# A change to a kernel

A Trainium2 kernel in Tile. Each change is traced through the code before it is run; then its result is given, and at the end why.

## The inputs

From the reference program:

~~~python
D_MODEL = 1024
BATCH = 1
SEQ = 1024
DEPTH = 2
DEEPNORM_ALPHA = (2 * DEPTH) ** 0.25
DEEPNORM_BETA = (8 * DEPTH) ** -0.25
LN_EPS = 1e-5
N_EVEN = (DEPTH + 1) // 2
N_ODD = DEPTH // 2
GDN_HEADS = D_MODEL // 256
GDN_KDIM = 128
GDN_VDIM = 128
GDN_W = GDN_HEADS * GDN_VDIM
CONV_K = 4
GDN_CHUNK = 64
S5_W = D_MODEL // 2
S5_GROUP_CH = 16
S5_GROUPS = S5_W // S5_GROUP_CH
S5_STATE = 64
MIX_W = GDN_W + S5_W
IN_AB = 4 * GDN_W + 2 * GDN_HEADS + S5_W
ATTN_HEAD_DIM = 64
ATTN_HEADS = D_MODEL // ATTN_HEAD_DIM
DILATED_CONFIGS = ((128, 1), (512, 4), (2048, 16))
MOE_GROUPS = 4
EXPERTS_PER_GROUP = 8
N_EXPERTS = MOE_GROUPS * EXPERTS_PER_GROUP
EXPERT_FF = D_MODEL // 2
MOE_TOP_K = 2
MOE_BLOCK = 128
kernel_name = "hybrid_gdn_s5_dilated_hmoe_trunk"
~~~

The reference program's inputs, by name, type and shape:

~~~text
x: float32 [1, 1024, 1024]
w_in_ab: float32 [1, 1024, 2568]
conv_qkv: float32 [1, 4, 1536]
gdn_a_log: float32 [1, 4]
gdn_dt_bias: float32 [1, 4]
gdn_norm: float32 [1, 128]
s5_lam_re: float32 [1, 32, 64]
s5_lam_im: float32 [1, 32, 64]
s5_log_dt: float32 [1, 32]
s5_b_re: float32 [1, 32, 64, 16]
s5_b_im: float32 [1, 32, 64, 16]
s5_c_re: float32 [1, 32, 16, 64]
s5_c_im: float32 [1, 32, 16, 64]
s5_d: float32 [1, 512]
s5_w_glu: float32 [1, 512, 512]
w_out_ab: float32 [1, 1024, 1024]
w_qkv_c: float32 [1, 1024, 3072]
w_out_c: float32 [1, 1024, 1024]
ln_mix_g: float32 [2, 1024]
ln_mix_b: float32 [2, 1024]
router_group_w: float32 [2, 1024, 4]
router_group_b: float32 [2, 4]
router_expert_w: float32 [2, 1024, 32]
router_expert_b: float32 [2, 32]
moe_w_gate: float32 [2, 32, 1024, 512]
moe_w_up: float32 [2, 32, 1024, 512]
moe_w_down: float32 [2, 32, 512, 1024]
ln_ffn_g: float32 [2, 1024]
ln_ffn_b: float32 [2, 1024]
~~~

## The kernel

This version passes the check below. Parts that the changes do not touch are left out, as marked.

~~~python
import math
from contextlib import nullcontext
import numpy as np
import concourse.bass as bass
import concourse.tile as tile
from concourse import mybir
from concourse.bass import ds
F32 = mybir.dt.float32
F32R = mybir.dt.float32r
BF16 = mybir.dt.bfloat16
I32 = mybir.dt.int32
AF = mybir.ActivationFunctionType
OP = mybir.AluOpType
# ... lines 14 to 18 left out
KT = 8
NE = 32
# ... lines 21 to 28 left out
BLOCKS = 24
# ... lines 30 to 34 left out
LAT = {"k": 6.9, "norm": 6.96, "dec": 9.17, "lt": 2, "x": 31.32, "t0": 0.9, "a": 0.96, "p": 1.6, "o": 0.43, "kb": 6.9,
       "nw": 0.81, "vn": 0.47, "sq": 1.2, "s": 0.65, "u": 6, "sx": 8.84, "sy": 3.6, "sw": 2}
# ... lines 37 to 44 left out
def _layout():
    j = np.arange(128)[:, None]
    i = np.arange(128)[None, :]
    f = {
        "ident": j == i,
# ... lines 50 to 74 left out
    shared = ("ident", "ones", "pref4", "pref32", "eidx", "tokv", "ridx", "pidx", "half", "keyb")
# ... lines 76 to 97 left out
    }
WAIT = object()
MM = 0.22
def weave(trunk, *streams):
    now, ready = 0.0, {s: 0.0 for s in streams}
    ahead, gate = [], None
    info = mybir.DependencyInfo(mybir.DependencyClass.NoSync, mybir.DependencyReason.DATA)
    while ready:
        for s in [s for s in ready if ready[s] <= now]:
            trunk.last = None
            v = next(s, None)
            if v is None:
                del ready[s]
                break
            if v is not WAIT:
                if trunk.last is not None:
                    if s is not streams[-1]:
                        ahead.append((now, trunk.last))
                    else:
                        while ahead and ahead[0][0] < now - SLACK:
                            gate = ahead.pop(0)[1]
                        if gate is not None:
                            trunk.tc.add_manual_dep(trunk.last, gate.name, info, reason="fills a gap")
                now += v[0]
                ready[s] = now + v[1]
                break
        else:
            now = min(ready[s] for s in ready if ready[s] > now)
class Trunk:
    def __init__(self, tc, I, out):
        self.tc, self.nc, self.I, self.out = tc, tc.nc, I, out
        self.cf = [None, None]
    def pool(self, name, bufs=1, psum=False, side=None):
        kw = {"space": PSUM} if psum else {}
        if side:
            kw["side"] = side
        return self.tc.tile_pool(name=name, bufs=bufs, reuse_waits="tile", **kw)
    def dram(self, name, shape, dt=F32):
        return self.nc.dram_tensor(name, shape, dt, kind="Internal").ap()
    def mm(self, *args, **kw):
        self.last = self.nc.tensor.matmul(*args, **kw).ins
    def tr(self, *args):
        self.last = self.nc.tensor.transpose(*args).ins
    def bank(self, name, tag):
        return self.ps.tile([128, 512], F32, name=name, tag=tag, bufs=self.banks[tag])
    def consts(self, i, p):
        self.cf[i] = p.tile([128, CF_AT["all"][i]], F32, name=f"cf{i}")
        self.nc.sync.dma_start(self.cf[i], self.I[f"cf{i}"])
    def c(self, k):
        i, o, n = CF_AT[k]
        return self.cf[i][:, o:o + n]
    def bcast_rows(self, tl, src, n):
        return self.nc.sync.dma_start(tl, bass.AP(tensor=src.tensor, offset=src.offset, ap=[[0, 128], [1, n]]))
    def row_stats(self, wk, r):
        nc = self.nc
        st = wk.tile([128, 2, 6], F32, name="ln_st", tag="ln_st", bufs=3)
        for a in range(2):
            nc.vector.bn_stats(st[:, a], r[:, a * 512:(a + 1) * 512])
        mv = wk.tile([128, 9], F32, name="ln_mv", tag="ln_mv", bufs=3)
        nc.vector.bn_aggr(mv[:, 0:2], st.rearrange("p a b -> p (a b)"))
        nc.vector.tensor_scalar(mv[:, 2:3], mv[:, 1:2], LN_EPS, None, op0=OP.add)
        nc.vector.tensor_scalar(mv[:, 8:9], mv[:, 0:1], -1.0, None, op0=OP.mult)
        self.rsqrt(mv[:, 2:3], mv[:, 3:8])
        return mv
    def rsqrt(self, v, w):
        self.nc.scalar.activation(w[:, 0:1], v, AF.Sqrt)
        self.newton(v, w)
    def newton(self, v, w):
        nc = self.nc
        s, r, q, n, o = (w[:, i:i + 1] for i in range(5))
        nc.vector.reciprocal(r, s)
        nc.vector.scalar_tensor_tensor(q, r, v, r, op0=OP.mult, op1=OP.mult)
        nc.vector.tensor_scalar(n, q, -0.5, 1.5, op0=OP.mult, op1=OP.add)
        nc.vector.tensor_mul(o, r, n)
    def layer_norm(self, r, mv, g, b):
        nc = self.nc
        last = nc.scalar.activation(r, r, AF.Identity, bias=mv[:, 8:9])
        nc.vector.scalar_tensor_tensor(r, r, mv[:, 7:8], g, op0=OP.mult, op1=OP.mult)
        return last, nc.vector.tensor_tensor(r, r, b, op=OP.add)
    def router_weights(self, l, wk, wp, ps):
# ... lines 178 to 183 stand in the diff
        rb = wp.tile([128, 36], F32, name="orb", bufs=1)
        self.bcast_rows(rb, self.I["rb"][l], 36)
        sw = wp.tile([128, 2, 36], F32, name="osw", bufs=1)
        for i, w in ((1, wb), (0, wr)):
            nc.vector.tensor_tensor(w, wr, gb[:, i, :, None].to_broadcast([128, KT, 36]), op=OP.mult)
            nc.vector.tensor_reduce(sw[:, i], w.rearrange("p k n -> p n k"), axis=AX.X, op=OP.add)
        p = ps.tile([128, 512], F32, name="lgW", tag="m")
        nc.tensor.matmul(p[:, :72], self.ones, sw.rearrange("p i n -> p (i n)"), start=True, stop=True)
# ... lines 192 to 204 stand in the diff
    def route(self, t0, t1, R, lg, first, wk, ps):
        nc = self.nc
        n = t1 - t0
        ts = slice(t0, t1)
        i = [0]
        if t0 == 0:
            R["pt"] = ps.tile([128, 512], F32, name="ptab", tag="ptab", bufs=1)
        def T(shape, dt=F32):
            i[0] += 1
            return wk.tile([128, 4, *shape], dt, name=f"rt{i[0]}", tag=f"rt{i[0]}", bufs=1)[:, :n]
        def bc(ap, w):
            return ap[:, :, None].to_broadcast([128, n, w])
        def top(src, m, pref, out, op):
            w = src.shape[2]
            nc.vector.tensor_reduce(m, src, axis=AX.X, op=OP.max)
            eq, mx = T([w]), T([])
            if n == 1:
                nc.vector.scalar_tensor_tensor(eq[:, 0], src[:, 0], m, self.c(pref), op0=OP.is_equal, op1=OP.mult)
            else:
                nc.vector.tensor_tensor(eq, src, bc(m, w), op=OP.is_equal)
                nc.vector.tensor_tensor(eq, eq, self.c(pref)[:, None, :].to_broadcast([128, n, w]), op=OP.mult)
            nc.vector.tensor_reduce(mx, eq, axis=AX.X, op=OP.max)
            nc.vector.tensor_tensor(out, eq, bc(mx, w), op=op)
        M = [R["M"][:, k, ts] for k in range(2)]
        others, el = T([4]), T([NE])
        top(lg[:, ts, 0:4], R["max"][:, 0, ts], "pref4", others, OP.not_equal)
        nc.vector.scalar_tensor_tensor(
            el.rearrange("p t (g e) -> p t g e", g=4), others[:, :, :, None].to_broadcast([128, n, 4, 8]), -1e30,
            lg[:, ts, 4:36].rearrange("p t (g e) -> p t g e", g=4), op0=OP.mult, op1=OP.add)
        top(el, R["max"][:, 1, ts], "pref32", M[0], OP.is_equal)
        nc.vector.scalar_tensor_tensor(el, M[0], -3e38, el, op0=OP.mult, op1=OP.add)
        top(el, R["max"][:, 2, ts], "pref32", M[1], OP.is_equal)
        Mb = T([NE], BF16)
        nc.vector.tensor_tensor(Mb, M[0], M[1], op=OP.add)
        pr = ps.tile([128, 512], F32, name="rank", tag="rank", bufs=1)
        terms = [(0, self.triu, Mb)]
        if t0:
            terms.append((0, self.onesb, R["acc"][:, None, :].to_broadcast([128, n, NE])))
        for j in range(n - 1):
            terms.append((j + 1, self.onesb, Mb[:, j:j + 1].to_broadcast([128, n - 1 - j, NE])))
        for q, (j, w, x) in enumerate(terms):
            nc.tensor.matmul(pr[:, j * NE:n * NE], w, x, start=(q == 0), stop=(q == len(terms) - 1))
        vals = T([2, 2, NE], BF16)
        tokv = self.c("tokv").rearrange("p (a t k) -> p a t k", a=2, k=2)
        for k in range(2):
            for part in range(2):
                nc.vector.tensor_tensor(vals[:, :, k, part], M[k],
                                        tokv[:, part, ts, k:k + 1].to_broadcast([128, n, NE]), op=OP.mult)
        rank = pr[:, :n * NE].rearrange("p (t e) -> p t e", e=NE)
        for k in range(2):
            pk = T([NE])
            rk = R["rk"][:, k, ts]
            if n == 1:
                nc.vector.tensor_tensor_reduce(out=pk[:, 0], in0=rank[:, 0], in1=M[k][:, 0], scale=1.0, scalar=0.0,
                                               op0=OP.mult, op1=OP.add, accum_out=rk)
            else:
                nc.vector.tensor_tensor(pk, rank, M[k], op=OP.mult)
                nc.vector.tensor_reduce(rk, pk, axis=AX.X, op=OP.add)
# ... lines 263 to 269 stand in the diff
                                     stop=(t1 == NT and k + part == 2))
        if t1 < NT:
            a = wk.tile([128, NE], BF16, name="acc", tag=f"acc{t0}", bufs=1)
            acc = T([NE])[:, 0]
            nc.vector.tensor_reduce(acc, Mb.rearrange("p t e -> p e t"), axis=AX.X, op=OP.add)
            if t0:
                nc.vector.tensor_tensor(a, acc, R["acc"], op=OP.add)
            else:
                nc.vector.tensor_copy(a, acc)
            R["acc"] = a
            return
        assert n == 1
        cnt = pr[:, 256:256 + NE]
        nc.tensor.matmul(cnt, self.onesb, R["acc"], start=True, stop=False)
        nc.tensor.matmul(cnt, self.onesb, Mb[:, 0], start=False, stop=True)
        none = T([NE])[:, 0]
        nc.vector.tensor_scalar(none, cnt, self.c("pidx"), float(BIG), op0=OP.is_le, op1=OP.mult)
        fx = slice(0, FIXED)
        nc.vector.tensor_tensor(first[:, 0, fx], pt[:, fx], none[:, fx], op=OP.add)
        R["end"] = nc.vector.tensor_scalar(first[:, 1, fx], first[:, 0, fx], 1, None, op0=OP.logical_shift_right)
        nc.vector.tensor_tensor(R["tab"], pt, none, op=OP.add)
        nc.vector.tensor_copy(R["cnt"], cnt)
    def sort(self, ov, first, small, order, wk, ps):
        nc = self.nc
        w = wk.tile([NE, 256], F32, name="osort", tag="ovw", bufs=1)
        key, hot, tmp, tab = w[:, 0:32], w[:, 32:64], w[:, 64:96], w[:, 128:256]
        kp, rank = w[:, 96:97], w[:, 97:98]
        ident = self.ident[:NE, :NE]
        nc.vector.scalar_tensor_tensor(key, ov[:NE, 0], float(NE), self.c("keyb")[:NE], op0=OP.mult, op1=OP.add)
        nc.vector.tensor_tensor(tmp, key, ident, op=OP.mult)
        nc.vector.tensor_reduce(kp, tmp, axis=AX.X, op=OP.add)
        nc.vector.tensor_scalar(tmp, key, kp, None, op0=OP.is_gt)
        nc.vector.tensor_reduce(rank, tmp, axis=AX.X, op=OP.add)
        nc.vector.tensor_scalar(hot, self.c("ridx")[:NE, :NE], rank, None, op0=OP.is_equal)
        p = ps.tile([128, 512], F32, name="soP", tag="m")
        nc.tensor.transpose(p[:NE, :128], ov[:, 2], self.ident)
        nc.vector.tensor_copy(tab, p[:NE, :128])
        p = ps.tile([128, 512], F32, name="soQ", tag="m")
        nc.tensor.matmul(p[0:1, 64:96], self.c("pidx")[:NE], hot, start=True, stop=True)
        nc.tensor.matmul(p[:, 96:128], rank.to_broadcast([NE, 128]), ident, start=True, stop=True)
        nc.tensor.matmul(p[:, 0:NE], tab, hot, start=True, stop=True)
        for a in range(2):
            nc.tensor.matmul(p[64 * a:64 * a + 64, NE:2 * NE], tab[:, 0:64], hot, start=True, stop=True)
        nc.vector.tensor_copy(order, p[0:1, 64:96])
        nc.vector.tensor_copy(ov[:, 1], p[:, 96:128])
        lg = slice(FIXED, LARGE)
        nc.vector.tensor_copy(first[:, 0, lg], p[:, lg])
        nc.vector.tensor_scalar(first[:, 1, lg], first[:, 0, lg], 1, None, op0=OP.logical_shift_right)
        d = p[:, NE + LARGE:2 * NE]
        h = SMALL // 2
        for a in range(2):
            r = slice(64 * a, 64 * a + 64)
            nc.vector.tensor_copy(small[r, SMALL:], d[r, a * h:a * h + h])
        nc.vector.tensor_scalar(small[:, SMALL:], small[:, SMALL:], 1, None, op0=OP.logical_shift_right)
        nc.vector.tensor_scalar(small[:, :SMALL], d, 2.0, self.c("half")[:, 0:1], op0=OP.mult, op1=OP.add)
    def gates(self, R, lg, gate, place, wk):
        nc = self.nc
        def T(name, shape):
            return wk.tile([128, NT, *shape], F32, name=name, bufs=1)
        mg, m1, m2 = (R["max"][:, i] for i in range(3))
        sh, pg, e2, den = T("gsh", [4]), T("gpg", []), T("ge2", []), T("gden", [])
        nc.vector.tensor_tensor(sh, lg[:, :, 0:4], mg[:, :, None].to_broadcast([128, NT, 4]), op=OP.subtract)
        nc.scalar.activation(sh, sh, AF.Exp)
        nc.vector.tensor_reduce(pg, sh, axis=AX.X, op=OP.add)
        nc.vector.reciprocal(pg, pg)
        nc.vector.tensor_sub(e2, m2, m1)
        nc.scalar.activation(e2, e2, AF.Exp)
        nc.vector.tensor_scalar(den, e2, 1.0, None, op0=OP.add)
        nc.vector.reciprocal(den, den)
        nc.vector.tensor_mul(gate[:, :, 0], pg, den)
        nc.vector.tensor_mul(gate[:, :, 1], gate[:, :, 0], e2)
        ef = T("gef", [])
        for k in range(2):
            M = R["M"][:, k]
            nc.vector.tensor_tensor(M, M, self.c("eidx")[:, None, :].to_broadcast([128, NT, NE]), op=OP.mult)
            nc.vector.tensor_reduce(ef, M, axis=AX.X, op=OP.add)
            nc.vector.scalar_tensor_tensor(ef, R["rk"][:, k], float(NE), ef, op0=OP.mult, op1=OP.add)
            nc.vector.tensor_copy(place[:, :, k], ef)
    def table(self, l, place):
        nc = self.nc
# ... lines 350 to 367 left out
    def split(self, src, hi, lo, eng=None):
        nc = self.nc
        nc.scalar.activation(hi, src, AF.Copy)
# ... lines 371 to 388 left out
    def weights(self, src):
# ... lines 390 to 395 left out
        W = []
        for c in range(2):
# ... lines 398 to 402 left out
            with after(nc.scalar):
                self.last_hi = nc.scalar.activation(hi, r[:, h], AF.Copy)
# ... lines 405 to 412 left out
    def transposed(self, xg, a, ps):
        px = ps.tile([128, 512], F32, name="px", tag="m")
        for k in range(4):
            self.nc.tensor.transpose(px[:, k * 128:(k + 1) * 128], xg[:, (4 * a + k) * 128:(4 * a + k + 1) * 128],
                                     self.ident)
        return px.rearrange("p (k t) -> p k t", k=4)
    def large(self, hd, yd, xg, gi, si, wsrc, wk, ps, before=False, behind=False):
# ... lines 420 to 429 left out
        W = []
# ... lines 431 to 447 left out
        for f in range(4):
            nc.tensor.transpose(ph[:, f * 128:(f + 1) * 128], hdn[:, f * 128:(f + 1) * 128], self.ident)
        hh = wk.tile([128, 4, 128], F32R, name="hh", tag="hh", bufs=1)
        hl = wk.tile([128, 4, 128], F32R, name="hl", tag="hl", bufs=1)
        W = self.weights(wsrc(4)) if behind else []
# ... lines 453 to 465 left out
        nc.scalar.activation(ot[:, 0:512], po[0], AF.Copy)
# ... lines 467 to 470 left out
    def small(self, hd, yd, xg, gi, si, wsrc, X, held, wk, ps):
        nc = self.nc
        if not X:
            self.gather(hd, xg, gi)
            x = wk.tile([128, KT, 2, 64], F32, name="xs", tag="xh")
            for a in range(2):
# ... lines 477 to 480 left out
                else:
                    nc.scalar.activation(o, px, AF.Copy)
# ... lines 483 to 489 left out
        W = [self.raw_weights(wsrc(q)) for q in range(6)] if held == 1 else []
# ... lines 491 to 506 left out
        for f in range(2):
            nc.tensor.transpose(ph[:, f * 128:(f + 1) * 128], hdn[:, f * 128:(f + 1) * 128], self.ident)
        hs = wk.tile([128, 2, 2, 64], F32, name="hs", tag="hh", bufs=1)
        nc.vector.tensor_copy(hs.rearrange("p f a t -> p (f a t)"), ph[:, 0:256])
        W = W[4:]
# ... lines 512 to 522 left out
        if held is not None:
            E = self.held["E"]
            a, v = self.ends[held]
            with self.tc.issue_after(a.ins) if a else nullcontext():
                nc.scalar.activation(E[held][sides[0]], po[sides[0]], AF.Copy)
# ... lines 528 to 532 left out
        with self.tc.issue_after(self.last_hi.ins):
            nc.scalar.activation(ot, po, AF.Copy)
# ... lines 535 to 541 left out
        wk.tile([128, D], F32, name="ot", tag="ot", bufs=1)
# ... lines 543 to 659 left out
    def overflow(self, ov, over, wk, ps):
# ... lines 661 to 664 left out
        cnt, rank = ov[:BLOCKS, 0], ov[:BLOCKS, 1]
        idx = self.c("pidx")[:BLOCKS]
        nc.vector.tensor_scalar(cap, rank, float(LARGE) - 0.5, None, op0=OP.is_lt)
# ... lines 668 to 685 left out
        for i in range(2):
            nc.tensor.matmul(p[0:1, i * BLOCKS:(i + 1) * BLOCKS], f[:, i:i + 1], self.ident[:BLOCKS, :BLOCKS],
# ... lines 688 to 693 left out
    def row_tile(self, t, hd, a, scale):
        ld = self.nc.sync.dma_start(a, hd[t * 128:(t + 1) * 128, :])
        if scale:
            self.last_a = self.nc.scalar.activation(a, a, AF.Copy, scale=ALPHA)
# ... lines 698 to 708 left out
    def combine(self, l, hd, yd, gate, rows, hot, diag, wk, ps, nx, done):
# ... lines 710 to 730 left out
        def rest(t):
            ST[t] = wk.tile([128, 10], F32, name="fst", tag="fst", bufs=3)
            if t >= H and not l:
                nc.scalar.activation(A[t], A[t], AF.Copy, scale=ALPHA)
                self.gated(t, A[t], Y[t], gate, ST[t])
        def norm(t):
            a, st, y = A[t], ST[t], Y[t]
            if l:
# ... lines 739 to 741 left out
                for h in halves:
                    if pe:
                        nc.tensor.matmul(p[:, h], self.ident if t < H else al, a[:, h], start=True, stop=False)
# ... lines 745 to 751 left out
                if pe:
                    nc.scalar.activation(a, p, AF.Copy, accum_out=st[:, 0:1])
# ... lines 754 to 763 left out
            if l and t < PEH:
                nc.scalar.activation(st[:, 1:2], st[:, 0:1], AF.Copy, scale=-1.0 / D)
# ... lines 766 to 814 left out
    def next_x(self, t, o, h1d, xTh, xTl, ps):
# ... lines 816 to 818 left out
        for q in range(2):
            pt = ps.tile([128, 512], F32, name="ct", tag="ct", bufs=3)
            for k in range(4):
                kk = 4 * q + k
                nc.tensor.transpose(pt[:, k * 128:(k + 1) * 128], o[:, kk * 128:(kk + 1) * 128], self.ident)
            self.split(pt.rearrange("p (k t) -> p k t", k=4), xTh[:, 4 * q:4 * q + 4, ts],
                       xTl[:, 4 * q:4 * q + 4, ts])
    def out_weights(self, k, raw, wp, eng=None):
        hi = wp.tile([128, D], F32R, name=f"ohi{k}")
        lo = wp.tile([128, D], F32R, name=f"olo{k}")
# ... lines 829 to 839 left out
    def out_stage(self, l, ytd, W, last, po, first_ps, xd, hd, gate, first, place, ov, rp, wk, wp,
                  part):
        nc = self.nc
        g = wp.tile([128, D], F32, name="og", bufs=1)
        b = wp.tile([128, D], F32, name="ob", bufs=1)
        lg = rp.tile([128, NT, 36], F32, name="lg")
        ps = None
# ... lines 847 to 849 left out
        for t in range(NT):
# ... lines 851 to 878 left out
            if t == 0:
                wr = self.router_weights(l, wk, wp, ps)
            mv = self.row_stats(wk, r)
            rT = wk.tile([128, KT, 128], F32, name="orT", tag="orT", bufs=1)
            for q in range(2):
                pt = ps.tile([128, 512], F32, name="opt", tag="m")
                for k in range(4):
                    kk = 4 * q + k
                    nc.tensor.transpose(pt[:, k * 128:(k + 1) * 128], r[:, kk * 128:(kk + 1) * 128], self.ident)
                nc.scalar.activation(rT[:, 4 * q:4 * q + 4], pt.rearrange("p (k t) -> p k t", k=4), AF.Copy)
            self.logits(t, rT, mv, wr, lg, wk, ps)
# ... lines 890 to 897 left out
    def project_weights(self, src, wp):
        nc = self.nc
        W = []
        for q in range(2):
            r = wp.tile([128, 512], F32, name="praw", tag="praw")
            nc.sync.dma_start(r, src[:, q * 512:(q + 1) * 512])
            hi = wp.tile([128, 512], F32R, name="phi", tag="phi")
            lo = wp.tile([128, 512], F32R, name="plo", tag="plo")
# ... lines 906 to 925 left out
    def value_parts(self, V, vp, a):
# ... lines 927 to 930 left out
        for c in range(2):
            self.last_a = nc.scalar.activation(hi[:, c], r[:, c], AF.Copy)
            self.last_v = nc.vector.tensor_tensor(lo[:, c], r[:, c], hi[:, c].bitcast(F32), op=OP.subtract)
        return hi, lo
    def values(self, t, W, xTh, xTl, V, ps):
# ... lines 936 to 943 left out
        def out():
            nc.scalar.activation(V[:, t, 0:512], p[0], AF.Copy)
            nc.vector.tensor_copy(V[:, t, 512:1024], p[1])
        return out
    def attention(self, xTh, xTl, xp, V, ytd, ps, wp):
        nc = self.nc
        self.banks = {"pj": 2}
        ps.tile([128, D], F32, name="s", tag="s")
        am = wp.tile([128, 1024], F32, name="amask", bufs=1)
# ... lines 953 to 956 left out
        with self.pool("at", 2) as ap, self.tc.manual_schedule(engines={mybir.EngineType.PE}):
# ... lines 958 to 979 left out
            def transposed(u):
# ... lines 981 to 983 left out
                for j0 in range(0, i + 1, 4):
                    j1 = min(j0 + 4, i + 1)
                    pp = ps.tile([128, 512], F32, name="pp", tag="pp", bufs=2)
                    for j in range(j0, j1):
                        nc.tensor.transpose(pp[:, (j - j0) * 128:(j - j0 + 1) * 128],
                                            sm[:, j * 128:(j + 1) * 128], self.ident)
                    v = pp[:, :(j1 - j0) * 128].rearrange("p (j q) -> p j q", q=128)
                    if j0 == 0:
                        nc.scalar.activation(pt[:, j0:j1], v, AF.Copy)
# ... lines 993 to 997 left out
            def out(u):
# ... lines 999 to 1010 left out
                nc.scalar.activation(yts[pr][:, ts], po[:, :128], AF.Copy)
# ... lines 1012 to 1014 left out
            def fillers():
                yield from self.qk(pairs, xTh, xTl, ap, wp)
# ... lines 1017 to 1056 left out
    def qk(self, pairs, xTh, xTl, ap, wp):
        nc = self.nc
        lo_half, hi_half = slice(0, 64), slice(64, 128)
        def load(n, q):
            r = wp.tile([128, 256], F32, name="praw", tag="praw")
            nc.sync.dma_start(r, self.I["wqk"][n // 2, n % 2][:, q * 256:(q + 1) * 256])
            hi = wp.tile([128, 256], F32R, name="phi", tag="phi", bufs=4)
            lo = wp.tile([128, 256], F32R, name="plo", tag="plo", bufs=4)
            nc.scalar.activation(hi, r, AF.Copy)
            nc.gpsimd.tensor_tensor(lo, r, hi.bitcast(F32), op=OP.subtract)
            return hi, lo
        W = [load(0, q) for q in range(4)]
        for n in range(16):
# ... lines 1070 to 1073 left out
            for c in range(2):
# ... lines 1075 to 1088 left out
                for a, (h, g) in enumerate(((lo_half, hi_half), (hi_half, lo_half))):
                    if n % 2 == 0:
                        nc.scalar.activation(QS[a][h, cs], p[h], AF.Copy, scale=0.125)
# ... lines 1092 to 1094 left out
                    for o in (h, g):
                        nc.scalar.activation(KH[a][o, cs], p[h], AF.Copy)
# ... lines 1097 to 1101 left out
    def gdn_gates(self, xTh, xTl, wk, gk):
# ... lines 1103 to 1112 left out
        for a in range(2):
# ... lines 1114 to 1119 left out
            nc.scalar.activation(baT[:, h], p[:16], AF.Copy)
        p2 = self.bank("ba_t", "m")
        for c in range(8):
            self.tr(p2[:, c * 16:(c + 1) * 16], baT[:, c * 128:(c + 1) * 128], self.ident[:16, :16])
# ... lines 1124 to 1176 left out
    def gdn_project(self, i, W, xTh, xTl, wk, out):
# ... lines 1178 to 1180 left out
        def conv(a, p):
            acc = wk.tile([128, 512], F32, name="acc", tag="acc")
            nc.scalar.activation(acc, p, AF.Copy, scale=cw[:, 3:4])
# ... lines 1184 to 1195 left out
    def gdn_in(self, h, H, gk):
# ... lines 1197 to 1231 left out
        for c0, cs in halves:
# ... lines 1233 to 1243 left out
            for c in range(4):
                self.tr(pb[:, c * 128:(c + 1) * 128],
                                    bnk[:, c0 + c:c0 + c + 1].to_broadcast([128, 128]), self.ident)
# ... lines 1247 to 1277 left out
    def gdn_inverse(self, H, gk):
# ... lines 1279 to 1290 left out
        for c0, cs in halves:
            p = M("t0")
            for c in range(4):
                self.tr(p[:, c * 128:(c + 1) * 128], TT[:, c0 + c], self.ident)
            nc.scalar.activation(tt[:, cs], v4(p), AF.Copy)
# ... lines 1296 to 1328 left out
    def gdn_out(self, h, H, ytd, gk, done, gated):
# ... lines 1330 to 1341 left out
        for c0, cs in halves:
            pk = M("pk")
            for c in range(4):
                self.tr(pk[:, c * 128:(c + 1) * 128], kq[:, c0 + c, 0:128], self.ident)
# ... lines 1346 to 1348 left out
            for c in range(4):
                self.tr(pv[:, c * 128:(c + 1) * 128], vT[:, (c0 + c) * 128:(c0 + c + 1) * 128], self.ident)
# ... lines 1351 to 1354 left out
        for c0, cs in halves:
# ... lines 1356 to 1358 left out
            nc.scalar.activation(nw[:, cs], v4(pw), AF.Copy)
# ... lines 1360 to 1362 left out
        for c in range(8):
# ... lines 1364 to 1383 left out
            nc.scalar.activation(oT[:, c], po[:, :128], AF.Copy)
# ... lines 1385 to 1388 left out
        for c0, cs in halves:
            pn = M("opn")
            self.mm(pn, self.c("mean"), sq[:, cs].rearrange("p c i -> p (c i)"), start=True, stop=False)
            for c in range(4):
                self.mm(pn[:, c * 128:(c + 1) * 128], ssq[:, c0 + c:c0 + c + 1].to_broadcast([128, 128]),
                                 self.ident, start=False, stop=(c == 3))
# ... lines 1395 to 1442 left out
        mul, sub, add = nc.vector.tensor_mul, nc.vector.tensor_sub, nc.vector.tensor_add
# ... lines 1444 to 1530 left out
    def s5_u(self, u, W, xTh, xTl, udr, wk):
        nc = self.nc
        def put(a, p):
            uP = wk.tile([128, 8, 64], F32, name="uP", tag="acc")
            nc.scalar.activation(uP, p.rearrange("p (c r) -> p r c", r=8), AF.Copy)
# ... lines 1536 to 1547 left out
    def s5_pair(self, g0, u, y, toep, bk):
# ... lines 1549 to 1567 left out
        t, W = T("t"), T("W")
        gtt(lay(W), rev(self.P[0]), bc(self.BA), op=OP.mult)
        gtt(lay(t), rev(self.P[1]), bc(self.BB), op=OP.mult)
        gtt(W, W, t, op=OP.add)
        ps = self.bank("s5w", "s")
        for g in range(2):
            self.tr(ps[:, g * 128:(g + 1) * 128], W[:, g], self.ident)
# ... lines 1575 to 1577 left out
        nc.scalar.activation(W1, pw, AF.Copy)
        nc.scalar.activation(W2[:, :, 0:64], pw[:, :, 64:128], AF.Copy)
        nc.scalar.activation(W2[:, :, 64:128], pw[:, :, 0:64], AF.Copy, scale=-1.0)
# ... lines 1581 to 1620 left out
        py = self.bank("s5y", "s")
# ... lines 1622 to 1626 left out
        nc.scalar.activation(y, v2(py), AF.Copy)
        yield 1.3, LAT['sw']
# ... lines 1629 to 1663 left out
    def mixer0(self, ytd, p):
        nc = self.nc
        udr, ydr = self.dram("udr", [512, 8, 128]), self.dram("ydr", [512, 8, 128])
        def pool(name, bufs=1, **kw):
# ... lines 1668 to 1670 left out
        self.ps = pool("ps0", space=PSUM)
# ... lines 1672 to 1681 left out
        wp = pool("wp", 2)
        wk = pool("wk", 2)
# ... lines 1684 to 1689 left out
        W0 = self.project_weights(win[4], wp)
# ... lines 1691 to 1742 left out
        def project(op, h):
# ... lines 1744 to 1752 left out
            W = W0 if i == 4 else self.project_weights(win[i], wp)
            yield from self.gdn_project(i, W, xTh, xTl, wk, lambda a: t[:, 4 * a:4 * a + 4, o:o + 128])
        def fill():
            left = FILL.split()
            while left:
# ... lines 1758 to 1767 left out
                if op == "U":
                    yield from self.s5_u(n, self.project_weights(win[16 + n], wp), xTh, xTl, udr, wk)
# ... lines 1770 to 1772 left out
            for q in (wk, wp, xp):
# ... lines 1774 to 1842 left out
    def run(self):
        nc, I = self.nc, self.I
        with self.pool("c") as p:
            self.consts(0, p)
            self.ident, self.ones = self.c("ident"), self.c("ones")
# ... lines 1848 to 1862 left out
            for l in range(2):
# ... lines 1864 to 1866 left out
                else:
                    self.ps = alloc("aps", 2, space=PSUM)
                    with self.pool("awp", 2) as wp:
                        *out, op = self.attention(xTh, xTl, xp, V, ytd, self.ps, wp)
# ... lines 1871 to 1882 left out
                with self.pool(f"ow{l}", 2) as wk, self.pool(f"owp{l}") as wp:
                    self.out_stage(l, ytd, *out, xd, hd, gate, first, place, ov, pools[-1], wk, wp,
# ... lines 1885 to 1888 left out
                with self.pool(f"mx{l}", side="right") as xp, self.pool(f"rawb{l}", RAWB, side="right") as rawb, \
# ... lines 1890 to 1906 left out
                    def tail():
# ... lines 1908 to 1916 left out
                        else:
# ... lines 1918 to 1920 left out
                            nc.vector.tensor_scalar(al, self.ident, ALPHA, None, op0=OP.mult)
                            dg = vp.tile([128, NT - H, 2, 128], F32, name="cdg")
                            for u in range(H, NT):
                                for k in range(2):
                                    nc.vector.tensor_scalar(dg[:, u - H, k], self.ident, gate[:, u, k:k + 1], None,
# ... lines 1926 to 1947 left out
                with self.pool(f"cw{l}", 2, side="right") as wk, self.pool(f"cps{l}", psum=True) as ps:
# ... lines 1949 to 1954 left out
                    nc.scalar.activation(wk.tile([128, 1], F32, name="warm", bufs=1), self.ident[:, 0:1], AF.Sqrt)
# ... lines 1956 to 1963 left out
def layouts(d):
# ... lines 1965 to 1974 left out
    o = {
# ... lines 1976 to 1993 left out
        "wr": np.stack([_pack(np.concatenate([d["router_group_w"][l], d["router_expert_w"][l]], 1)).reshape(128, 8, 36)
                        for l in range(2)]),
        "rb": np.concatenate([d["router_group_b"], d["router_expert_b"]], 1),
# ... lines 1997 to 2017 left out
~~~

## The check

Each version is built for the chip and then run in the instruction-level simulator with its race detector on. The run must end, and the outputs must be finite and agree with the reference within bounds. A version can fail by a data race, a semaphore race, a deadlock, NaN or inf, wrong values, a read of memory that it has not written, or a refusal by the build. The simulator fills memory that was never written with NaN and refuses most reads of bytes that still belong to an earlier tile. Tile gives a tile its slot at its first write; tiles of one tag take their slots in the order in which the code first writes them, while other ready work may be reordered; a deadlock over slots is found when the kernel is built. The race detector takes semaphore waits and drains, with what follows from them, as order. Queue order serves between TensorE's matmuls and transposes, except in the row-tile case below; on another engine it does not order a compute instruction's write after an earlier compute instruction's read, whatever the distance. It also counts as data races, when nothing orders them, two engines on one PSUM bank and 32-partition quadrant, reads included; two matmuls from different row tiles of one tiling mode into one bank and quadrant; and two Pool instructions in which different Q7 cores both read or both write the same 16 partitions, the cores being counted from each operand's start partition. A wait on an engine's compute instruction covers its earlier compute instructions. Most reads of SBUF or PSUM bytes last written under another tensor's name are refused, padding included.

## Change 1, to the kernel above

~~~diff
--- before.py
+++ after.py
@@ -178,6 +178,8 @@
         nc = self.nc
         wr = wp.tile([128, KT, 36], F32, name="owr", bufs=1)
         nc.sync.dma_start(wr, self.I["wr"][l])
+        both = wp.tile([128, 36], F32, name="olb", bufs=1)
+        nc.vector.tensor_tensor(both, self.ident[:, 0:36], self.ident[:, 64:100], op=OP.add)
         wb = wk.tile([128, KT, 128], F32, name="owb", tag="orT", bufs=1)[:, :, :36]
         gb = wp.tile([128, 2, KT], F32, name="ogb", bufs=1)
         nc.sync.dma_start(gb, self.I["lnm"][l])
@@ -192,13 +194,21 @@
         nc.vector.tensor_tensor(rb, rb, p[:, 36:72], op=OP.add)
         sw = sw[:, 0]
         nc.vector.tensor_copy(sw, p[:, :36])
-        return wr, sw, rb
+        return wr, both, sw, rb
     def logits(self, t, rT, mv, W, lg, wk, ps):
         nc = self.nc
-        wr, sw, rb = W
+        wr, both, sw, rb = W
         p = ps.tile([128, 512], F32, name="lgP", tag="m")
         for k in range(KT):
-            nc.tensor.matmul(p[:, :36], rT[:, k, :], wr[:, k, :], start=(k == 0), stop=(k == KT - 1))
+            a = k % 2 * 64
+            nc.tensor.matmul(p[a:a + 36, 128:256], wr[:, k, :], rT[:, k, :], start=(k < 2), stop=(k >= KT - 2))
+        h = wk.tile([128, 128], F32, name="lgh", tag="lgh", bufs=1)
+        if t == 0:
+            nc.vector.memset(h, 0.0)
+        nc.scalar.activation(h[0:36], p[0:36, 128:256], AF.Copy)
+        nc.vector.tensor_copy(h[64:100], p[64:100, 128:256])
+        p = ps.tile([128, 512], F32, name="lgQ", tag="rank", bufs=1)
+        nc.tensor.matmul(p[:, :36], h, both, start=True, stop=True)
         d = wk.tile([128, 36], F32, name="lgd", tag="lgd")
         nc.vector.scalar_tensor_tensor(d, sw, mv[:, 8:9], p[:, :36], op0=OP.mult, op1=OP.add)
         nc.vector.scalar_tensor_tensor(lg[:, t, :], d, mv[:, 7:8], rb, op0=OP.mult, op1=OP.add)
@@ -263,7 +273,7 @@
         pt = R["pt"][:, :NE]
         for t in range(n):
             for k in range(2):
-                oh = wk.tile([128, 128], BF16, name="oh", tag="oh", bufs=4)
+                oh = wk.tile([128, 128], BF16, name="oh", tag="oh", bufs=3)
                 nc.vector.tensor_scalar(oh, self.c("ridx"), R["rk"][:, k, t0 + t:t0 + t + 1], None, op0=OP.is_equal)
                 for part in range(2):
                     nc.tensor.matmul(pt, oh, vals[:, t, k, part], start=(t0 + t + k + part == 0),
~~~

### Trace

1. The diff, hunk by hunk.
- Hunk 1 (`router_weights`): adds `both`, [128, 36] fp32 in `wp`, written by VectorE as `ident[:, 0:36] + ident[:, 64:100]`.
- Hunk 2, first part: `both` joins the returned tuple and is unpacked in `logits`.
- Hunk 2, matmul loop: the operands swap. `wr[:, k, :]` becomes stationary and `rT[:, k, :]` moving. The output goes to `p[a:a + 36, 128:256]` of `lgP` (tag "m"), with `a` 0 or 64.
- Hunk 2, new tile: `h`, [128, 128] fp32 in `wk`, tag "lgh", `bufs=1`, allocated on every call. It gets a memset under `if t == 0`, a ScalarE copy into `h[0:36]` and a VectorE copy into `h[64:100]`.
- Hunk 2, new matmul: PSUM tile `lgQ`, tag "rank", `bufs=1`, written from `h` and `both`. `d` now reads `lgQ`.
- Hunk 3 (`route`): tag "oh" goes from 4 slots to 3.

2. Is `both` written before its read, and what does it hold? `ident[j, i]` is 1 where j == i. So `both[j, n]` is 1 for j == n and for j == 64 + n, with n in 0..35. The one `tensor_tensor` covers all 128 partitions and 36 columns. Both inputs start at partition 0, in the same quadrant. It is traced at `t == 0` in `router_weights`, ahead of the first `logits` call, and `wp` stays open over `out_stage`. The tile is fully written under its own name.

3. The accumulation loop, KT = 8. `k % 2 * 64` gives a = 0, 64, 0, 64, 0, 64, 0, 64.
- k = 0: partitions 0..35, start. k = 1: partitions 64..99, start.
- k = 2 to 5: neither flag; k = 4 adds into 0..35 and k = 5 into 64..99.
- k = 6: partitions 0..35, stop. k = 7: partitions 64..99, stop.

The shapes agree: the stationary is [128, 36], the moving operand [128, 128], the output [36, 128] fp32. That is bytes 512..1023 of a 2 KiB bank. The output start partitions 0 and 64 are among the allowed tile positions.

4. Does the start at k = 1 clear the written-bits of the group opened at k = 0? The Trainium skill, "PSUM — Partial Sum Buffer", states that a first matmul clears the bank only over the quadrants it writes, ⌈M/32⌉·32 partitions from its first partition, and that groups in different quadrants of one bank are independent. With M = 36 that is 64 partitions. The even group covers quadrants 0 and 1, and the odd group quadrants 2 and 3. The sets are disjoint, so each group keeps its bits. All eight matmuls contract over 128 rows from partition 0, so they differ in column tile and share the row tile; the row-tile conflict does not arise.

5. Do the two evacuations collide? `nc.scalar.activation(h[0:36], p[0:36, 128:256], AF.Copy)` reads quadrants 0 and 1, and `nc.vector.tensor_copy(h[64:100], p[64:100, 128:256])` reads quadrants 2 and 3. The two engines share no bank and quadrant. Each reads only partitions and columns that the matmuls of step 3 wrote. ScalarE and VectorE may both read PSUM, and `h[0:36]` and `h[64:100]` are disjoint in SBUF. At t = 0 both copies follow the memset as write after write on the tile `h`, which Tile tracks.

6. The arithmetic of `nc.tensor.matmul(p[:, :36], h, both, start=True, stop=True)`. The result is `out[m, n] = sum_j h[j, m] * both[j, n] = h[n, m] + h[64 + n, m]`, the even partial sum plus the odd one for token m and column n. That equals the old `rT.T @ wr`, provided rows 36..63 and 100..127 of `h` are finite, since `both` is zero on them. The stationary operand is the whole of `h`, so all 128 partitions are read, 512 bytes each.

7. Who writes partitions 36..63 and 100..127 of `h`? The line `h = wk.tile([128, 128], F32, name="lgh", tag="lgh", bufs=1)` sits inside `logits`, which `out_stage` calls in `for t in range(NT)`. Each call makes a new tile in the single "lgh" slot.
- t = 0: `nc.vector.memset(h, 0.0)` writes 128 partitions, and the copies overwrite 72 of them. The matmul reads bytes that this tile wrote.
- t = 1: `if t == 0` is false. The new tile receives 0..35 and 64..99 only, 72 partitions. The other 28 + 28 = 56 partitions, 56 × 512 = 28,672 bytes, were last written by the memset of the t = 0 tile.
- A middle trip and the last are the same as t = 1. The value of `NT` stands in left-out lines; SEQ = 1024 in row tiles of 128 gives 8 trips.

With one slot the old bytes would be zeros, and the sum would come out right numerically. The simulator, however, refuses most reads of bytes that still belong to an earlier tile. The matmul on the t = 1 tile reads such bytes on every schedule, in layer 0 already.

8. Does `lgQ` under tag "rank" deadlock or need a new bank? `route` already allocates `pr = ps.tile([128, 512], F32, name="rank", tag="rank", bufs=1)`, with the same shape and slot count. Provided the same `ps` reaches both calls, the tag gains no slot; the call of `route` is in left-out lines. `lgQ` is written by one matmul, and its only reader is `scalar_tensor_tensor(d, sw, mv[:, 8:9], p[:, :36], ...)` in the same call. `pr` is written and last read inside one `route` call, ending at `tensor_copy(R["cnt"], cnt)` on the final one. The tiles alternate in code order, and no reader of one needs a later tile of the tag. The read of `lgQ` covers columns 0..35 on 128 partitions, which the matmul wrote, with a single PSUM tensor input.

9. Tag "oh" at 3 slots. Each `oh` is written by one `tensor_scalar` and read by the two matmuls that follow it. Successive tiles need slots in turn, and the fourth needs the first released, which happens after its two matmuls into `pt`. Those depend on `vals` and the first `oh`, both written earlier. Fewer slots means less overlap, with no cycle.

10. Space. The added SBUF is 160 bytes per partition for `both` (144, padded to a multiple of 32) and 512 for `h`, against 256 freed from "oh". The growth is small, and the total cannot be formed from the printed lines.

11. Weighing. Steps 2 to 6, 8 and 9 close on printed lines. A refusal for space remains possible but rests on nothing printed. Step 7 holds on every schedule: the memset is guarded by `t == 0`, while the tile is new on each trip. The forecast is that the build succeeds and t = 0 runs, and that the matmul on `h` at t = 1 is refused for reading partitions 36..63 and 100..127, which still hold the earlier tile's data.

Verdict before the run: it reads memory that it has not written, or goes out of bounds (chance of passing: 5 in 100).

### Result

The version read memory that it had not written, or went out of bounds.

~~~text
RuntimeError: Attempt to read data for sbuf tensor lgh_5356 (id: 800) accessed memory that's potentially conflicting with
  - lgh_5250 (line 205, 
~~~

## Trying a fix

Step 7 found this fault. The message names the tile being read, `lgh_5356` (id 800), against the earlier `lgh_5250`, whose line 205 counts out to the `h = wk.tile(...)` line. It is cut after that line number. Each new tile needs its own zeros in rows 36..63 and 100..127.

~~~diff
--- before.py
+++ after.py
@@ -204,6 +204,5 @@
             nc.tensor.matmul(p[a:a + 36, 128:256], wr[:, k, :], rT[:, k, :], start=(k < 2), stop=(k >= KT - 2))
         h = wk.tile([128, 128], F32, name="lgh", tag="lgh", bufs=1)
-        if t == 0:
-            nc.vector.memset(h, 0.0)
+        nc.vector.memset(h, 0.0)
         nc.scalar.activation(h[0:36], p[0:36, 128:256], AF.Copy)
         nc.vector.tensor_copy(h[64:100], p[64:100, 128:256])
~~~

Every `lgh` tile now gets all 128 partitions and 128 columns written under its own name before the two copies replace 72 rows, so the matmul reads only its own bytes, with exact zeros in the other 56 rows. Slots and space stay the same. What remains is what later trips hid: the alternation of `lgQ` with `pr` under tag "rank", and the changed order of summation, which could move a near tie in the routing. Both look minor. Chance of passing: 88 in 100.

The patched version passed the check.

The run confirms that a `memset` of the whole `h` on each call removes the refusal: each `lgh` tile now owns its zeros. With one slot the values that the matmul reads are the same as before, so the patch only quiets the check. It was not run on a chip. The order of `memset` before both copies was already there at t = 0. The patch gives up only the clearing done once, under `if t == 0`. The sharing of tag "rank" by `lgQ` and `pr` and the new order of summation passed the check too, in this combination only; no hunk was tested alone. That the two tiles alternate, as the try has it, is not shown: `route` takes the row tiles from `t0` to `t1`, so several `lgQ` tiles may come between two `pr` tiles.

## Why change 1 failed

The check gives the rule that decides the case: most reads under one tensor's name are refused where the bytes were last written under another, and this matmul's read is, whatever value they hold and whatever factor multiplies them.

Before the change no such tile existed. The logits matmul read `rT`, filled on each trip by its two copies, and `wr`, filled by its DMA and then rewritten in place by a VectorE `tensor_tensor` in `router_weights`.

On a chip (not run), likely only the checker objects: with one slot those partitions keep the zeros of the first memset, and `both` is zero on those rows.

The trace in hindsight. Step 7 decided it, and its counts of 72 and 56 partitions and 28,672 bytes hold. Step 11 is wrong to say that step 8 closes on printed lines: step 8 itself says that the call of `route` is left out. Its sentence that the tiles alternate in code order has no printed support either; its conclusion needs only that no reader of one tile waits for a later tile of the tag. Step 7 took 8 trips from SEQ, step 8 assumed one `ps` for both users of tag "rank", and step 10 could not total the space; all three rested on left-out lines. The failing run reached the simulator, which settles the doubts over space and slot deadlock. The patched version keeps the two accumulation groups in separate quadrants, the split evacuation, `lgQ` under "rank" and "oh" at 3 slots, so steps 4, 5, 8 and 9 hold for the check.

To carry over. Where a memset is guarded to the first trip of a loop, check whether the `tile()` call is also inside the loop. If it is, list the partitions and columns that each later trip writes against those its reader takes, rows multiplied by zero included.
